# A change to a kernel

A Trainium2 kernel in raw Bass. Each change is traced through the code before it is run; then its result is given, and at the end why.

## The inputs

From the reference program:

~~~python
D_MODEL = 1024
BATCH = 1
SEQ = 512
DEPTH = 1
N_META = 16
BLOCK = 128
PAD = BLOCK - N_META
WINDOW = 128
A_HEADS = 8
A_KV_HEADS = 2
A_HEAD_DIM = 64
B_HEADS = 8
B_HEAD_DIM = 64
B_Q_RANK = 256
B_KV_RANK = 128
IDX_HEADS = 4
IDX_DIM = 64
TOPK_MAX = 256
N_BUCKETS = 32
MAX_DISTANCE = 128
TOTAL_HEADS = A_HEADS + B_HEADS
D_FF = -(-8 * D_MODEL // (3 * 256)) * 256
EPS = 1e-6
NEG = -1e30
IN_WIDTHS = (A_HEADS * A_HEAD_DIM, A_KV_HEADS * A_HEAD_DIM, A_KV_HEADS * A_HEAD_DIM,
             B_Q_RANK, B_KV_RANK, IDX_HEADS * IDX_DIM, IDX_DIM, IDX_HEADS, 2 * D_MODEL)
IN_SPLITS = tuple(sum(IN_WIDTHS[:i + 1]) for i in range(len(IN_WIDTHS) - 1))
D_IN = sum(IN_WIDTHS)
HEAD_DIM = 64
A_HEADS_2 = D_MODEL // 256
A_V_DIM = 2 * HEAD_DIM
A_WIDTH = A_HEADS_2 * A_V_DIM
B_HEADS_2 = D_MODEL // 128
B_KV_HEADS = max(1, B_HEADS_2 // 4)
B_GROUP = B_HEADS_2 // B_KV_HEADS
B_WIDTH = B_HEADS_2 * HEAD_DIM
D_FF_2 = -(-8 * D_MODEL // (3 * 256)) * 256
VA_W = A_WIDTH
def setup_inputs(seed=0):
    out = dict(first_inputs(seed))
    for name, value in second_inputs(seed + 1).items():
        if name != "x":
            out[name + "_2"] = value
    return out
def setup_inputs(seed=0):
    import zlib
    import numpy as np
    out = dict(_drawn_inputs(seed))
    spreads = {}
    factors = {'b_gates': 8.0,
     'q_norm_g': 8.0,
     'kv_norm_g': 4.826,
     'idx_k_ln_g': 3.27,
     'idx_k_ln_b': 5.704,
     'sinks': 8.0,
     'norm_mix_2': 3.536,
     'lambda_q1_2': 8.0,
     'lambda_k1_2': 3.091,
     'subln_gain_2': 6.679,
     'sink_logits_2': 64.0,
     'norm_ffn_2': 4.061,
     'norm_final_2': 8.052,
     'lambda_q2_2': 8.0,
     'lambda_k2_2': 8.0}
    for name, (base, spread) in spreads.items():
        noise = np.random.default_rng([zlib.crc32(name.encode()), seed]).standard_normal(out[name].shape)
        drawn = base * np.exp(spread * noise) if base else spread * noise
        out[name] = jnp.asarray(drawn.astype(out[name].dtype))
    for name, factor in factors.items():
        out[name] = (out[name] * factor).astype(out[name].dtype)
    return out
~~~

## The kernel

This version passes the check below. Parts that the changes do not touch are left out, as marked.

~~~python
from contextlib import ExitStack
import numpy as np
import concourse.bass as bass
from concourse import mybir
F32 = mybir.dt.float32
F32R = mybir.dt.float32r
BF16 = mybir.dt.bfloat16
I32 = mybir.dt.int32
ACT = mybir.ActivationFunctionType
ALU = mybir.AluOpType
AX_X = mybir.AxisListType.X
P = 128
D = 1024
KD = D // P
SEQ = 512
NB = SEQ // P
META = 16
NKEY = META + SEQ
MC = NB
FF = 2816
NFH = FF // P // 2
HD = 64
NH = 8
# ... lines 24 to 27 left out
BUCKETS = 32
QSCALE = HD ** -0.5
LAMBDA0 = 0.8 - 0.6
RSQRT_SEED = float(0x5F3759DF)
NEAR = 2 * P
LEN_A = NEAR + P - 1
LEN_B = NKEY + P - 1
# ... lines 35 to 59 left out
KC = {n: kc for n, _, kc, _ in PHASES}
# ... lines 61 to 70 left out
ROWS = [("attn_norm_g", KD), ("ffn_norm_g", KD), ("final_norm_g", KD), ("norm_mix_2", KD), ("norm_ffn_2", KD),
        ("norm_final_2", KD), ("b_gates", 2 * KD), ("q_norm_g", 2), ("subln_gain_2", 1)]
ROW = {}
NROWS = 0
for _n, _s in ROWS:
    ROW[_n] = NROWS
# ... lines 77 to 79 left out
class Tally:
    def __init__(self, eng, sem):
        self.eng, self.sem, self.n, self.off = eng, sem, 0, 0
    def link(self, ins):
        ins.then_inc(self.sem, 1)
        self.n += 1
        self.eng.wait_ge(self.sem, self.off + self.n)
# ... lines 87 to 113 left out
def build(nc, t, out):
    with ExitStack() as ctx:
        def sem(name):
            return ctx.enter_context(nc.semaphore(name))
# ... lines 118 to 120 left out
        def at(name, shape, offset, dt=F32):
            n = int(np.prod(shape[1:])) * size[dt]
            assert offset + n <= nc.sbuf_usable_end, (name, offset + n - nc.sbuf_usable_end)
            return nc.alloc_sbuf_tensor_at(name, shape, dt, offset=offset), -(-(offset + n) // 32) * 32
        def keep(name, shape, dt=F32):
            tensor, top[0] = at(name, shape, top[0], dt)
            return tensor
        hT = keep("hT", [P, KD, SEQ])
        stage = keep("stage", [P, 2, NFH * P])
# ... lines 130 to 133 left out
        ident = keep("ident", [P, P])
        identb = keep("identb", [P, P], BF16)
        ones = keep("ones", [P, P])
        gvec = keep("gvec", [P, NROWS])
        bhalf = keep("bhalf", [P, 2 * KD])
# ... lines 139 to 141 left out
        tab = keep("tab", [BUCKETS + 1, 2 * NH])
        wuv = keep("wuv", [P, NH * HD])
        wukT = keep("wukT", [P, 4, P])
        metaT = keep("metaT", [P, 2, KD, META])
# ... lines 146 to 149 left out
        st = keep("st", [P, 12, NH])
# ... lines 151 to 153 left out
        lam = keep("lam", [P, 4])
        neglam = keep("neglam", [P, 1])
        gate0 = top[0]
        gate = keep("gate", [P, 2 * KD, SEQ])
        xin, o = at("xin", [P, NB, D], gate0)
        metain, o = at("metain", [META, 2, D], o)
        junk, o = at("junk", [P, D], o)
        wuk, o = at("wuk", [P, NH * HD], o)
        rows, o = at("rows", [NROWS, P], o)
        lam4, o = at("lam4", [P, 4, HD], o)
        lamj, o = at("lamj", [P, HD], o)
        assert o <= top[0]
        hn0 = top[0]
        hn = keep("hn", [P, 2, KD, SEQ], F32R)
        oA, o = at("oA", [P, 2, 4, SEQ], hn0, F32R)
        oB, _ = at("oB", [P, 2, 4, SEQ], o, F32R)
        W3, o = at("W3", [P, 3, NKEY], o)
        PT, o = at("PT", [P, 2, (NB + 1) * P], o)
        lat, o = at("lat", [P, 2, P], o)
        assert o <= top[0]
        W6, o = at("W6", [P, 3, 2, NKEY], gate0)
# ... lines 175 to 180 stand in the diff
        biasB, o = at("biasB", [P, NH, NKEY], o)
        akT, o = at("akT", [P, NKEY], o)
        avn, o = at("avn", [P, NB + 1, P], o)
        cT, o = at("cT", [P, NKEY], o)
        cn, o = at("cn", [P, NB + 1, P], o)
        o1 = o
        bqT, o = at("bqT", [P, 2, SEQ], o)
        bqg, o = at("bqg", [P, 2, 2, SEQ], o, F32R)
        acc, o = at("acc", [P, NB, NKEY], o1)
# ... lines 190 to 199 left out
        on, o4 = at("on", [P, NB, SEQ], o2)
# ... lines 201 to 206 left out
        selm, _ = at("selm", [P, NB, NKEY], o, BF16)
        diag, o6 = at("diag", [P, NB, P], o)
        sq, o6 = at("sq", [P, SEQ], o6)
        sqacc, _ = at("sqacc", [P, 2, SEQ], tail)
        hotA, o5 = at("hotA", [BUCKETS + 1, LEN_A], tail)
        hotB, o5 = at("hotB", [BUCKETS + 1, LEN_B], o5)
        fA, o5 = at("fA", [NH, LEN_A], o5)
        assert o5 <= o
        fB, _ = at("fB", [NH, LEN_B], o1)
# ... lines 216 to 218 left out
        yw, _ = at("yw", [P, NB, SEQ], o)
# ... lines 220 to 229 left out
        yn, _ = at("yn", [P, NB, SEQ], tail)
        W3b, o = at("W3b", [P, 3, META + WIN2], ar0)
        PTb, o = at("PTb", [P, 2, WIN2 + P], o)
        mix, o = at("mix", [P, 2, KD, SEQ], ar0, F32R)
        mix32, _ = at("mix32", [P, 3, SEQ], o)
        hid, o = at("hid", [P, 2, NFH, SEQ], ar0, F32R)
        ft, o = at("ft", [P, 5, SEQ], o)
        assert o <= tail
        hgf, _ = at("hgf", [P, KD, SEQ], hn0)
        yout, _ = at("yout", [P, 2, D], gate0)
        psL = ctx.enter_context(nc.psum_tensor("psL", [P, 2, 512], F32))
        psS = ctx.enter_context(nc.psum_tensor("psS", [P, 4, 512], F32))
        def o_bank(i):
            return psS[:, 1, :] if i == 1 else psL[:, 1, :]
        psT = ctx.enter_context(nc.psum_tensor("psT", [P, 2, 512], F32))
        fA_dram = nc.dram_tensor("bias_by_distance_A", [NH, P, LEN_A + 1], F32).ap()
        fB_dram = nc.dram_tensor("bias_by_distance_B", [NH, P, LEN_B + 1], F32).ap()
        w_in = [sem(f"w_in{b}") for b in range(2)]
        hi = [sem(f"hi{b}") for b in range(2)]
        lo = [sem(f"lo{b}") for b in range(2)]
        mm = [sem(f"mm{b}") for b in range(2)]
# ... lines 251 to 258 stand in the diff
        diag_ok, bcast, R_ok, ssq_in, ssq_mm = [
            sem(n) for n in "diag_ok bcast R_ok ssq_in ssq_mm".split()]
        nat_t, nat_taken, nat_ok, key_t, key_taken, bqhi, bqlo = [
            sem(n) for n in "nat_t nat_taken nat_ok key_t key_taken bqhi bqlo".split()]
        lg_mm, lg_taken, lg_used = [sem(n) for n in "lg_mm lg_taken lg_used".split()]
        sel_ok, qabs_mm, qabs_ok = [sem(n) for n in "sel_ok qabs_mm qabs_ok".split()]
        th_ok = [sem(f"th_ok{b}") for b in range(2)]
        ph = {}
        for n in ("w1", "la", "df", "w2"):
            ph[n] = {k: sem(f"{n}_{k}") for k in "s neg p pt ptx pv lat o es on".split()}
        oT_mm, oT_taken, o_hi, o_lo = [sem(n) for n in "oT_mm oT_taken o_hi o_lo".split()]
        mix_ok, mix_hi, mix_lo, t_ok, hid_ok, hid_hi, hid_lo = [
            sem(n) for n in "mix_ok mix_hi mix_lo t_ok hid_ok hid_hi hid_lo".split()]
        h_sq, h_sq2, x2_sq, h_gain, hg_hi, hg_lo = [sem(n) for n in "h_sq h_sq2 x2_sq h_gain hg_hi hg_lo".split()]
        biasD_ok, biasW_ok, dist_ok, df_sum, y_sq, lam_e = [
            sem(n) for n in "biasD_ok biasW_ok dist_ok df_sum y_sq lam_e".split()]
        fin_gain, fin_t, fin_ok, fin_out = sem("fin_gain"), sem("fin_t"), sem("fin_ok"), [sem("fin_out0"), sem("fin_out1")]
        block = ctx.enter_context(nc.Block())
        def by_rows(w, k0=0, kc=None):
            v = w.rearrange("(k p) n -> p k n", p=P)
            return v if kc is None else v[:, k0:k0 + kc, :]
        win1, win2 = by_rows(t["w_in"][0]), by_rows(t["w_in_2"][0])
        @block.sync
        def _(sp):
            def load(name, i, b, src, col, piece=0, width=P):
                kc = KC[name]
                slot = stage[:, b, 0:kc * P].rearrange("p (k n) -> p k n", k=kc)
                if piece == 0 and not (name == "kv1" and isinstance(i, int) and i == 0):
                    sp.wait_ge(lo[b], PAIR0[name] + i)
# ... lines 288 to 297 stand in the diff
                load("iq1", 0, n, win1, 1152 + n * P)
            for n in range(4):
                for half in range(2):
                    load("aq1", n // 2, n % 2, win1, (n + 4 * half) * HD, half * HD, HD)
            for n in range(4):
                load("uq1", n // 2, n % 2, by_rows(t["w_uq"][0]), n * P)
            def layer_rest(l, win, gates_at, wa, wb, wo, wg, wu, wd):
                with sp.Fori(0, PAIRS[f"gates{l}"]) as i:
                    for b in range(2):
                        load(f"gates{l}", i, b, win, i * (2 * P) + (gates_at + b * P))
                with sp.Fori(0, PAIRS[f"br{l}"]) as i:
                    load(f"br{l}", i, 0, by_rows(wa), i * P)
                    load(f"br{l}", i, 1, by_rows(wb), i * P)
                with sp.Fori(0, PAIRS[f"out{l}"]) as i:
                    for b in range(2):
                        load(f"out{l}", i, b, by_rows(wo), i * (2 * P) + b * P)
                for half, ab in enumerate("ab"):
# ... lines 315 to 335 left out
            for n in range(NB):
                sp.wait_ge(fin_ok, 2 * n + 2)
                sp.dma_start(out[0, n * P:(n + 1) * P, :], yout[:, n % 2, :]).then_inc(fin_out[n % 2], 16)
            sp.wait_ge(fin_out[0], 32)
            sp.wait_ge(fin_out[1], 32)
        @block.gpsimd
        def _(pool):
# ... lines 343 to 349 left out
            for l, name in enumerate(("sinks", "sink_logits_2")):
                src = t[name]
                pool.dma_start(sinkb[:, l, :], bass.AP(tensor=src.tensor, offset=0, ap=[[0, P], [1, NH]])).then_inc(vec_in, 16)
            pool.dma_start(kvg[:], bass.AP(tensor=t["kv_norm_g"].tensor, offset=0, ap=[[0, P], [1, P]])).then_inc(vec_in, 16)
            for n, name in enumerate(("idx_k_ln_g", "idx_k_ln_b")):
                pool.dma_start(ikg[:, n, :], bass.AP(tensor=t[name].tensor, offset=0, ap=[[0, P], [1, HD]])).then_inc(vec_in, 16)
            for n, name in enumerate(("lambda_q1_2", "lambda_k1_2", "lambda_q2_2", "lambda_k2_2")):
                pool.dma_start(lam4[:, n, :], bass.AP(tensor=t[name].tensor, offset=0, ap=[[0, P], [1, HD]])).then_inc(lam_in, 16)
# ... lines 358 to 362 left out
            pool.wait_ge(fA_ok, 2)
# ... lines 364 to 369 left out
            def low(name, i, b):
                pool.wait_ge(hi[b], PAIR0[name] + i + 1)
                n = KC[name] * P
                pool.tensor_tensor(wl[:, b, 0:n], stage[:, b, 0:n], wh[:, b, 0:n].bitcast(F32), ALU.subtract).then_inc(lo[b], 1)
# ... lines 374 to 391 left out
                    pool.wait_ge(nat_t, 3)
                    pool.wait_ge(dist_ok, 3)
                    pool.memset(biasW[:, :, 0:META], 0.0)
                    pool.memset(biasW[:, :, META + WIN2:], 0.0)
                    for h in range(NH):
                        pool.tensor_scalar(biasW[:, h, META:META + WIN2], tmp[:, 0, 0:WIN2],
                                           -(2.0 ** -(h + 1.0)), None, ALU.mult).then_inc(biasW_ok, 1)
            lows("gates2")
            lows("br2")
# ... lines 401 to 416 stand in the diff
                    act.wait_ge(mm[b], PAIR0[name] + i)
                n = KC[name] * P
                act.activation(wh[:, b, 0:n], stage[:, b, 0:n], ACT.Copy).then_inc(hi[b], 1)
            def high_next(name, i, last):
                if not last:
                    high(name, i + 1, 0)
                elif AFTER[name]:
                    high(AFTER[name], 0, 0)
            def only_high(name):
                if PAIRS[name] == 2:
                    high(name, 0, 1)
                    high_next(name, 0, False)
                elif PAIRS[name] > 2:
                    with act.Fori(0, PAIRS[name] - 1) as i:
                        high(name, i, 1)
# ... lines 432 to 456 stand in the diff
            for k in range(2):
                g = ROW["q_norm_g"] + k
                act.activation(bqg[:, 0, k, :], bqT[:, k, :], ACT.Copy, scale=gvec[:, g:g + 1]).then_inc(bqhi, 1)
            only_high("uq1")
            for u in range(4 * NB):
                K = META + P * (u // 4 + 1)
                act.wait_ge(lg_mm, u + 1)
                if u >= 2:
                    act.wait_ge(lg_used, u - 1)
                src = psS[:, 2 * (u % 2):2 * (u % 2) + 2, :]
                if K > 512:
                    act.activation(relu[:, u % 2, :].rearrange("p (a b) -> p a b", a=2), src[:, :, 0:K // 2], ACT.Relu).then_inc(lg_taken, 1)
                else:
                    act.activation(relu[:, u % 2, 0:K], src[:, 0, 0:K], ACT.Relu).then_inc(lg_taken, 1)
            def gate_part(l, j):
                name, s = f"gates{l}", (j - 3) // 2
                if j >= 3 and j % 2 and s < 2 * KD:
# ... lines 474 to 476 left out
                    act.activation(gate[:, s, :], tmp[:, b, :], ACT.Tanh, bias=bias, scale=0.5).then_inc(th_ok[b], 1)
# ... lines 478 to 483 left out
            def softmax_unit(p, u, tile, col):
                act.wait_ge(p["neg"], u + 1)
                act.activation(tile, tile, ACT.Exp, bias=negm[:, col:col + 1],
                               accum_out=rsum[:, col:col + 1]).then_inc(p["p"], 1)
            def sink_part(p, l, i):
                act.wait_ge(p["es"], 2 * i + 1)
                act.activation(st[:, 3, :], st[:, 2, :], ACT.Exp).then_inc(p["es"], 1)
            def take_pt(p, u, chunks, dst):
# ... lines 492 to 497 left out
                act.activation(dst[:, 0:len(whole) * P], psT[:, 0, 0:len(whole) * P], ACT.Copy).then_inc(p["ptx"], 1)
            def heads_high(m, dst):
                for i in range(NB):
                    act.wait_ge(oT_taken, NB * m + i + 1)
                    act.activation(dst[:, 0, :, i * P:(i + 1) * P],
                                   tmp[:, i % 2, :].rearrange("p (c q) -> p c q", c=4), ACT.Copy).then_inc(o_hi, 1)
# ... lines 504 to 522 left out
            def branches(l):
                name, m0 = f"br{l}", (l - 1) * KD
                def pair(i, last):
# ... lines 526 to 529 left out
                    act.activation(mix[:, 0, bass.ds(i, 1), :], mix32[:, 2, :], ACT.Copy).then_inc(mix_hi, 1)
# ... lines 531 to 534 left out
            def squares_and_gain(name, norm, grow):
                def chunk(i, b):
                    act.wait_ge(ev[b], PAIR0[name] + i + 1)
                    act.wait_ge(h_sq2, 2 * i + (squares_cleared(norm) + b))
                    act.activation(sq[:], hT[:, bass.ds(2 * i + b, 1), :], ACT.Square).then_inc(h_sq, 1)
                    act.activation(hn[:, 0, bass.ds(2 * i + b, 1), :], hT[:, bass.ds(2 * i + b, 1), :], ACT.Copy,
                                   scale=gvec[:, bass.ds(2 * i + (grow + b), 1)]).then_inc(hg_hi, 1)
# ... lines 542 to 549 left out
            def swiglu(name, f0, early=0):
                def pair(i, last, early=False):
# ... lines 552 to 555 left out
                    act.activation(ft[:, 1, :], ft[:, 0, :], ACT.Tanh, scale=0.5).then_inc(t_ok, 1)
# ... lines 557 to 559 left out
                    act.activation(hid[:, 0, bass.ds(i, 1), :], ft[:, 4, :], ACT.Copy).then_inc(hid_hi, 1)
# ... lines 561 to 571 left out
            def chunk1(i, b):
                act.wait_ge(ev[b], PAIR0[name] + i + 1)
                act.wait_ge(h_sq2, 2 * i + (squares_cleared(1) + b))
                act.activation(sq[:], hT[:, bass.ds(2 * i + b, 1), :], ACT.Square).then_inc(h_sq, 1)
                act.wait_ge(h_gain, 2 * i + b + 1)
                act.activation(hn[:, 0, bass.ds(2 * i + b, 1), :], hT[:, bass.ds(2 * i + b, 1), :], ACT.Copy,
                               scale=gvec[:, bass.ds(2 * i + (ROW["norm_mix_2"] + b), 1)]).then_inc(hg_hi, 1)
# ... lines 579 to 596 left out
            for i in range(NB):
                act.wait_ge(y_sq, 2 * i)
                act.activation(sq[:], yn[:, i, :], ACT.Square).then_inc(y_sq, 1)
# ... lines 600 to 617 left out
            def chunk2(i, b):
                act.wait_ge(ev[b], PAIR0[name] + i + 1)
                act.wait_ge(h_sq2, 2 * i + (squares_cleared(3) + b))
                act.activation(sq[:], hT[:, bass.ds(2 * i + b, 1), :], ACT.Square).then_inc(h_sq, 1)
                act.activation(hgf[:, bass.ds(2 * i + b, 1), :], hT[:, bass.ds(2 * i + b, 1), :], ACT.Copy,
                               scale=gvec[:, bass.ds(2 * i + (ROW["norm_final_2"] + b), 1)]).then_inc(fin_gain, 1)
# ... lines 624 to 632 left out
        def _(v):
# ... lines 634 to 636 left out
            def low(name, i, b):
                if name in POOL_LOW:
                    return
                v.wait_ge(hi[b], PAIR0[name] + i + 1)
                n = KC[name] * P
                v.tensor_tensor(wl[:, b, 0:n], stage[:, b, 0:n], wh[:, b, 0:n].bitcast(F32), ALU.subtract).then_inc(lo[b], 1)
            def low_next(name, i, last):
                if not last:
                    low(name, i + 1, 0)
                elif AFTER[name]:
                    low(AFTER[name], 0, 0)
# ... lines 648 to 654 left out
            def rsqrt(x, y, n, parts=P):
                step, bits = rst[0:parts, 0:n], rsti[0:parts, 0:n]
                dv.link(v.tensor_scalar(bits, x.bitcast(I32), 1, None, ALU.logical_shift_right))
                dv.link(v.tensor_scalar(y.bitcast(I32), bits, -1.0, RSQRT_SEED, ALU.mult, ALU.add))
                for _ in range(3):
                    dv.link(v.scalar_tensor_tensor(out=step, in0=y, scalar=-0.5, in1=y, op0=ALU.mult, op1=ALU.mult))
                    dv.link(v.tensor_tensor(step, step, x, ALU.mult))
                    dv.link(v.scalar_tensor_tensor(out=y, in0=step, scalar=1.5, in1=y, op0=ALU.add, op1=ALU.mult))
            def diagonals(dst, r):
# ... lines 664 to 716 stand in the diff
                v.tensor_copy(dst[:, 0:META], psS[:, b, 0:META]).then_inc(ev[b], 1)
            def take_scaled(name, i, b, dst, by, scale=1.0):
                done(name, i, b)
# ... lines 720 to 729 stand in the diff
            low_next("bq1", 0, True)
            take_scaled("bq1", 0, 1, bqT[:, 1, :], R[:])
            v.wait_ge(ev[0], PAIR0["bq1"] + 1)
            v.wait_ge(ev[1], PAIR0["bq1"] + 1)
            dv.link(v.tensor_tensor(sq[:], bqT[:, 0, :], bqT[:, 0, :], ALU.mult))
            dv.link(v.tensor_tensor(tmp[:, 0, :], bqT[:, 1, :], bqT[:, 1, :], ALU.mult))
            v.tensor_tensor(sq[:], sq[:], tmp[:, 0, :], ALU.add).then_inc(ssq_in, 1)
            v.wait_ge(zeros, 1)
            v.wait_ge(nat_t, 1)
            for n, dst in enumerate((cn, ikn, avn)):
                dv.link(v.tensor_copy(dst[:, 0:NB, :], psS[:, n, :].rearrange("p (c f) -> p c f", c=NB)))
                ins = v.tensor_copy(dst[0:META, MC, :], psT[0:META, 0, n * P:(n + 1) * P])
            ins.then_inc(nat_taken, 1)
            v.wait_ge(nat_taken, 1)
            low("iq1", 0, 1)
# ... lines 745 to 757 left out
            v.wait_ge(vec_in, 80)
# ... lines 759 to 784 left out
            for k in range(2):
                g = ROW["q_norm_g"] + k
                v.scalar_tensor_tensor(out=bqg[:, 1, k, :], in0=bqT[:, k, :], scalar=gvec[:, g:g + 1], in1=bqg[:, 0, k, :].bitcast(F32),
                                       op0=ALU.mult, op1=ALU.subtract).then_inc(bqlo, 1)
# ... lines 789 to 794 left out
            v.tensor_copy(wukT[:], psS[:, 2, :].rearrange("p (c f) -> p c f", c=4)).then_inc(key_taken, 1)
            v.wait_ge(bcast, 2)
            v.tensor_copy(sq[:], psT[:, 1, :]).then_inc(R_ok, 1)
# ... lines 798 to 804 left out
            for u in range(4 * NB):
                i, h = divmod(u, 4)
                K = META + P * (i + 1)
# ... lines 808 to 810 left out
                v.scalar_tensor_tensor(out=acc[:, i, 0:K], in0=relu[:, u % 2, 0:K], scalar=iwn[:, i, h:h + 1],
                                       in1=acc[:, i, 0:K] if h else causal[:, NKEY - K:NKEY], op0=ALU.mult, op1=ALU.add).then_inc(lg_used, 1)
            v.wait_ge(lg_used, 4 * NB)
            def gate_part(l, j):
                if j >= 2 and j % 2 == 0 and (j - 2) // 2 < 2 * KD:
# ... lines 816 to 819 left out
                    v.tensor_tensor(tmp[:, b, :], psL[:, b, :], R[:], ALU.mult).then_inc(ev[b], 1)
            best = st[:, 9, :]
            ROUNDS = TOPK // 8
            def top_rounds(j):
                blk, n = divmod(j, ROUNDS // 2)
                K = META + P * (blk + 1)
# ... lines 826 to 830 left out
            def biased(p, u, tile, scores, bias, least, col):
                dv.link(v.tensor_tensor_reduce(out=tile, in0=scores, in1=bias, scale=1.0, scalar=least,
                                               op0=ALU.add, op1=ALU.max, accum_out=mx[:, col:col + 1]))
                v.tensor_scalar(negm[:, col:col + 1], mx[:, col:col + 1], -1.0, None, ALU.mult).then_inc(p["neg"], 1)
            def sink_sum(p, l, i):
                v.wait_ge(p["neg"], NH * (i + 1))
                v.tensor_tensor(st[:, 2, :], sinkb[:, l, :], negm[:, i * NH:(i + 1) * NH], ALU.add).then_inc(p["es"], 1)
            def sink_normed(p, i, dst):
# ... lines 839 to 842 left out
                v.tensor_tensor(dst[:, i, :].rearrange("p (h d) -> p h d", h=NH), psS[:, 2 * (i % 2) + 1, :].rearrange("p (h d) -> p h d", h=NH),
                                spread(st[:, 5, :], HD), ALU.mult).then_inc(p["on"], 1)
            def heads_low(m, dst, gain=None):
                for i in range(NB + 1):
                    if i < NB:
# ... lines 848 to 850 left out
                        if gain is None:
                            v.tensor_copy(tmp[:, i % 2, :], psS[:, i, :]).then_inc(oT_taken, 1)
                        else:
                            v.tensor_scalar(tmp[:, i % 2, :], psS[:, i, :], gain, 1.0 - LAMBDA0, ALU.mult, ALU.mult).then_inc(oT_taken, 1)
                    if i:
                        v.wait_ge(o_hi, NB * m + i)
                        c = slice((i - 1) * P, i * P)
                        v.tensor_tensor(dst[:, 1, :, c], tmp[:, (i - 1) % 2, :].rearrange("p (c q) -> p c q", c=4),
                                        dst[:, 0, :, c].bitcast(F32), ALU.subtract).then_inc(o_lo, 1)
# ... lines 860 to 862 left out
            for j in range(len(units) + 4):
                if j < len(units):
                    i, h, _, W, _ = units[j]
# ... lines 866 to 878 left out
            for h in range(NH):
                v.wait_ge(qabs_mm, h + 1)
                v.tensor_scalar(qabs[:, h, :], psL[:, h % 2, :], QSCALE, None, ALU.mult).then_inc(qabs_ok, 1)
            units = list(latent_units())
            p = ph["la"]
            for j in range(len(units) + 6):
                if j < len(units):
                    i, h, K, _ = units[j]
# ... lines 887 to 891 left out
                if j >= 5 and (j - 5) % NH == NH - 1:
# ... lines 893 to 896 left out
                    v.tensor_tensor(on[:, i, :].rearrange("p (h d) -> p h d", h=NH), o_bank(i).rearrange("p (h d) -> p h d", h=NH),
                                    spread(st[:, 5, :], HD), ALU.mult).then_inc(p["on"], 1)
                if 3 <= j < len(units) + 3:
# ... lines 900 to 903 left out
                    v.tensor_copy(lat[:, u % 2, :], psL[:, 0, 0:P]).then_inc(p["lat"], 1)
            heads_low(1, oB)
            def branches(l):
                name, m0 = f"br{l}", (l - 1) * KD
                def pair(i, last):
                    low(name, i, 1)
                    done(name, i, 0)
                    v.scalar_tensor_tensor(out=mix32[:, 0, :], in0=gate[:, bass.ds(i, 1), :], scalar=1.0, in1=psL[:, 0, :],
                                           op0=ALU.add, op1=ALU.mult).then_inc(ev[0], 1)
                    low_next(name, i, last)
                    done(name, i, 1)
                    v.scalar_tensor_tensor(out=mix32[:, 1, :], in0=gate[:, bass.ds(i + KD, 1), :], scalar=1.0, in1=psL[:, 1, :],
                                           op0=ALU.add, op1=ALU.mult).then_inc(ev[1], 1)
                    for b in range(2):
                        v.wait_ge(ev[b], PAIR0[name] + i + 1)
                    v.tensor_tensor(mix32[:, 2, :], mix32[:, 0, :], mix32[:, 1, :], ALU.add).then_inc(mix_ok, 1)
                    v.wait_ge(mix_hi, m0 + i + 1)
                    v.tensor_tensor(mix[:, 1, bass.ds(i, 1), :], mix32[:, 2, :], mix[:, 0, bass.ds(i, 1), :].bitcast(F32),
                                    ALU.subtract).then_inc(mix_lo, 1)
# ... lines 923 to 953 left out
            def swiglu(name, f0, head=None):
                def pair(i, last, head=None):
                    low(name, i, 1)
                    if head:
# ... lines 958 to 961 left out
                        v.tensor_copy(R[:], psT[:, 1, :]).then_inc(R_ok, 1)
                        v.wait_ge(R_ok, head[1])
                    done(name, i, 0)
                    v.tensor_tensor(ft[:, 0, :], psL[:, 0, :], R[:], ALU.mult).then_inc(ev[0], 1)
# ... lines 966 to 970 left out
                    v.tensor_tensor(ft[:, 3, :], psL[:, 1, :], R[:], ALU.mult).then_inc(ev[1], 1)
# ... lines 972 to 974 left out
                    v.tensor_tensor(hid[:, 1, bass.ds(i, 1), :], ft[:, 4, :], hid[:, 0, bass.ds(i, 1), :].bitcast(F32), ALU.subtract).then_inc(hid_lo, 1)
# ... lines 976 to 984 left out
            def add_down(name, i, b):
                done(name, i, b)
                n = bass.ds(2 * i + b, 1)
                v.tensor_tensor(hT[:, n, :], hT[:, n, :], psL[:, b, :], ALU.add).then_inc(ev[b], 1)
# ... lines 989 to 1000 left out
            def end_chunk(i, b):
# ... lines 1002 to 1009 left out
                v.tensor_tensor(sqacc[:, 1, :], sqacc[:, 1, :], tmp[:, 0, :], ALU.add).then_inc(x2_sq, 1)
# ... lines 1011 to 1036 left out
            v.tensor_copy(R[:], psT[:, 1, :]).then_inc(R_ok, 1)
# ... lines 1038 to 1053 left out
            v.tensor_tensor(tmp[:, 0, 0:WIN2], tmp[:, 0, 0:WIN2], dist[:, NEAR:NEAR + WIN2], ALU.add).then_inc(dist_ok, 1)
# ... lines 1055 to 1058 left out
            v.tensor_copy(van[0:META, MC, :], psT[0:META, 0, :]).then_inc(nat_taken, 1)
            v.wait_ge(nat_t, 3)
            v.tensor_copy(vbn[:, 0:NB, :], psS[:, 0, :].rearrange("p (c f) -> p c f", c=NB))
            v.tensor_copy(vbn[0:META, MC, :], psT[0:META, 1, 0:P]).then_inc(nat_taken, 1)
# ... lines 1063 to 1070 left out
            for j in range(16 + 4):
# ... lines 1072 to 1081 left out
                if 1 <= j < 17:
# ... lines 1083 to 1087 left out
                    v.scalar_tensor_tensor(out=W6[:, u % 3, 0, :], in0=W6[:, u % 3, 1, :], scalar=st[:, 6, 1:2], in1=W6[:, u % 3, 0, :],
                                           op0=ALU.mult, op1=ALU.add).then_inc(df_sum, 1)
                if j >= 4 and (j - 4) % 4 == 3:
# ... lines 1091 to 1093 left out
                    v.tensor_tensor(yn[:, i, :].rearrange("p (h d) -> p h d", h=4), psL[:, i % 2, :].rearrange("p (h d) -> p h d", h=4),
                                    spread(st[:, 7, 0:4], P), ALU.mult).then_inc(p["on"], 1)
            for i in range(NB):
                v.wait_ge(y_sq, 2 * i + 1)
                v.tensor_reduce(st[:, 8 + i // 2, 4 * (i % 2):4 * (i % 2) + 4], sq[:].rearrange("p (h d) -> p h d", h=4), AX_X, ALU.add).then_inc(y_sq, 1)
# ... lines 1099 to 1107 left out
            for j in range(len(units) + 5):
                if j < len(units):
                    i, h, _, n, _, _, b, _ = units[j]
                    W = n + META
# ... lines 1112 to 1140 left out
            for n in range(NB):
                if n >= 2:
                    v.wait_ge(fin_out[n % 2], 16)
                for half in range(2):
                    v.wait_ge(fin_t, 2 * n + half + 1)
                    v.tensor_scalar(yout[:, n % 2, half * 512:(half + 1) * 512], psS[:, 2 * (n % 2) + half, :], rs[:, n:n + 1], None,
                                    ALU.mult).then_inc(fin_ok, 1)
        @block.tensor
        def _(pe):
            def product(name, i, b, x, meta=None, made=None):
                pe.wait_ge(lo[b], PAIR0[name] + i + 1)
# ... lines 1152 to 1165 stand in the diff
                    product(name, first, 0, x, made=made)
                    product(name, first, 1, x)
                    first += 1
                if PAIRS[name] - first > 2:
                    with pe.Fori(first, PAIRS[name]) as i:
                        for b in range(2):
                            product(name, i, b, x, meta=meta)
                else:
                    for i in range(first, PAIRS[name]):
                        for b in range(2):
                            product(name, i, b, x, meta=meta)
            def sums(which, col):
                for n in range(NB):
                    ins = pe.matmul(psT[:, 1, col + n:col + n + 1], which[:, n * P:(n + 1) * P], ones[:, 0:1], start=True, stop=True)
                return ins
# ... lines 1181 to 1217 stand in the diff
                ins = pe.transpose(psT[0:META, 0, n * P:(n + 1) * P], src[:, 0:META], ident[:])
            ins.then_inc(nat_t, 1)
            products("iq1", hn)
            pe.wait_ge(ssq_in, 1)
            pe.wait_ge(R_ok, 1)
            sums(sq, 0).then_inc(ssq_mm, 1)
            products("aq1", hn)
            pe.wait_ge(nat_ok, 2)
            pe.wait_ge(nat_taken, 1)
            for n, src in enumerate((cn, ikn)):
                for c in range(NB):
                    pe.transpose(psS[:, n, c * P:(c + 1) * P], src[:, c, :], ident[:])
                pe.transpose(psT[:, 0, n * META:(n + 1) * META], src[0:META, MC, :], ident[0:META, 0:META])
            pe.wait_ge(wuk_in, 32)
            for c in range(4):
                ins = pe.transpose(psS[:, 2, c * P:(c + 1) * P], wuk[:, c * P:(c + 1) * P], ident[:])
# ... lines 1234 to 1239 left out
            for u in range(4 * NB):
                i, h = divmod(u, 4)
                K = META + P * (i + 1)
# ... lines 1243 to 1293 left out
            for j in range(len(units) + 3):
                if j < len(units):
                    i, h, k0, W, _ = units[j]
# ... lines 1297 to 1299 left out
                    pe.matmul(psS[:, 2 * (j % 2), 0:W], aqT[r, h % 4, i * P:(i + 1) * P], akT[r, k0:k0 + W], start=True, stop=True).then_inc(p["s"], 1)
# ... lines 1301 to 1321 left out
            for h in range(NH):
# ... lines 1323 to 1325 left out
                pe.matmul(psL[:, h % 2, :], wukT[r, h // 2, :], qT[r, h // 2, :], start=True, stop=True).then_inc(qabs_mm, 1)
# ... lines 1327 to 1331 left out
            for j in range(len(units) + 5):
                if j < len(units):
                    i, h, K, _ = units[j]
# ... lines 1335 to 1348 left out
                if j >= 4 and j - 4 < len(units):
# ... lines 1350 to 1354 left out
                    pe.matmul(o_bank(i)[:, h * HD:(h + 1) * HD], lat[:, u % 2, :], wuv[:, h * HD:(h + 1) * HD], start=True, stop=True).then_inc(p["o"], 1)
# ... lines 1356 to 1445 left out
            for j in range(len(units) + 4):
                if j < len(units):
                    i, h, lo_c, W, wcol, mcol, _, _ = units[j]
# ... lines 1449 to 1511 left out
~~~

## The check

Each version is built for the chip and then run in the instruction-level simulator with its race detector on. The run must end, and the outputs must be finite and agree with the reference within bounds. A version can fail by a data race, a semaphore race, a deadlock, NaN or inf, wrong values, a read of memory that it has not written, or a refusal by the build. The simulator fills memory that was never written with NaN and refuses most reads of bytes that still belong to an earlier tile.

## Change 1, to the kernel above

~~~diff
--- before.py
+++ after.py
@@ -175,6 +175,7 @@
         PT2, o = at("PT2", [P, 2, (NB + 1) * P], o)
         assert o <= hn0
         ar0 = top[0]
+        squares, _ = at("squares", [P, D], ar0)
         aqT, o = at("aqT", [P, 4, SEQ], ar0)
         biasA, o = at("biasA", [P, NH, NEAR], o)
         qabs, _ = at("qabs", [P, NH, SEQ], ar0)
@@ -251,8 +252,8 @@
         ev = [sem(f"ev{b}") for b in range(2)]
         dve_own = sem("dve_own")
         pool_own = sem("pool_own")
-        x_in, meta_in, rows_in, tab_in, vec_in, wuk_in, lam_in, lam_sum = [
-            sem(n) for n in "x_in meta_in rows_in tab_in vec_in wuk_in lam_in lam_sum".split()]
+        x_in, meta_in, g1_in, rows_in, tab_in, vec_in, wuk_in, lam_in, lam_sum = [
+            sem(n) for n in "x_in meta_in g1_in rows_in tab_in vec_in wuk_in lam_in lam_sum".split()]
         consts, zeros, gvec_t, gvec_ok, x_t, x_taken, xhi, xlo, x_sq, meta_sq, meta_ok, meta_t, metaT_ok = [
             sem(n) for n in "consts zeros gvec_t gvec_ok x_t x_taken xhi xlo x_sq meta_sq meta_ok meta_t metaT_ok".split()]
         f_mm, fA_ok, f_out, bias_in = [sem(n) for n in "f_mm fA_ok f_out bias_in".split()]
@@ -288,10 +289,23 @@
                     if name in ("kv1", "bq1", "kv2", "qa2"):
                         sp.wait_ge(mm[b], PAIR0[name] + i)
                 sp.dma_start(slot[:, :, piece:piece + width], src[:, :, bass.ds(col, width)]).then_inc(w_in[b], 16)
-            for n in range(NB):
-                sp.dma_start(xin[:, n, :], t["x"][0, n * P:(n + 1) * P, :]).then_inc(x_in, 16)
-            for n, col in enumerate((1024, 1408, 512, 640)):
-                load("kv1", n // 2, n % 2, win1, col)
+            kv_cols = (1024, 1408, 512, 640)
+            XQ = D // 4
+            for q in range(4):
+                sp.dma_start(xin[:, :, q * XQ:(q + 1) * XQ], t["x"][0].rearrange("(n p) d -> p n d", p=P)[:, :, q * XQ:(q + 1) * XQ]).then_inc(x_in, 16)
+                if q == 0:
+                    load("kv1", 0, 0, win1, kv_cols[0])
+            load("kv1", 0, 1, win1, kv_cols[1])
+            for name, n in ROWS[1:]:
+                src = t[name].rearrange("a (k p) -> (a k) p", p=P) if len(t[name].shape) == 2 else t[name].rearrange("(k p) -> k p", p=P)
+                sp.dma_start(rows[ROW[name]:ROW[name] + n, :], src).then_inc(rows_in, 16)
+            sp.dma_start(tab[0:BUCKETS, :], t["rel_bias"]).then_inc(tab_in, 16)
+            sp.dma_start(hotA[:], t["hot_a"]).then_inc(tab_in, 16)
+            sp.dma_start(hotB[:], t["hot_b"]).then_inc(tab_in, 16)
+            for n in range(2, 4):
+                load("kv1", 1, n % 2, win1, kv_cols[n])
+            sp.dma_start(wuk[:], t["w_uk"][0].rearrange("c h d -> c (h d)")).then_inc(wuk_in, 16)
+            sp.dma_start(wuv[:], t["w_uv"][0].rearrange("c h d -> c (h d)")).then_inc(wuk_in, 16)
             for n in range(2):
                 load("bq1", 0, n, win1, 768 + n * P)
             for n in range(2):
@@ -401,16 +415,9 @@
         @block.scalar
         def _(act):
             act.preload_act_table(ACT.Exp)
-            for name, n in ROWS:
-                src = t[name].rearrange("a (k p) -> (a k) p", p=P) if len(t[name].shape) == 2 else t[name].rearrange("(k p) -> k p", p=P)
-                act.dma_start(rows[ROW[name]:ROW[name] + n, :], src).then_inc(rows_in, 16)
-            act.dma_start(tab[0:BUCKETS, :], t["rel_bias"]).then_inc(tab_in, 16)
-            act.dma_start(hotA[:], t["hot_a"]).then_inc(tab_in, 16)
-            act.dma_start(hotB[:], t["hot_b"]).then_inc(tab_in, 16)
+            act.dma_start(rows[0:KD, :], t["attn_norm_g"].rearrange("a (k p) -> (a k) p", p=P)).then_inc(g1_in, 16)
             act.dma_start(metain[:, 0, :], t["meta_tokens"]).then_inc(meta_in, 16)
             act.dma_start(metain[:, 1, :], t["meta_tokens_2"]).then_inc(meta_in, 16)
-            act.dma_start(wuk[:], t["w_uk"][0].rearrange("c h d -> c (h d)")).then_inc(wuk_in, 16)
-            act.dma_start(wuv[:], t["w_uv"][0].rearrange("c h d -> c (h d)")).then_inc(wuk_in, 16)
             def high(name, i, b):
                 act.wait_ge(w_in[b], 16 * (LOAD0[name] + LOADS[name]) + i * (16 * LOADS[name]))
                 if not (name == "kv1" and isinstance(i, int) and i == 0):
@@ -432,25 +439,29 @@
                         high_next(name, i, False)
                 high(name, PAIRS[name] - 1, 1)
                 high_next(name, PAIRS[name] - 1, True)
-            act.wait_ge(x_in, 16 * NB)
-            for n in range(NB):
-                if n:
-                    act.wait_ge(x_sq, n)
-                act.activation(junk[:], xin[:, n, :], ACT.Square, accum_out=st[:, 0, n:n + 1]).then_inc(x_sq, 1)
             act.wait_ge(meta_in, 32)
-            act.wait_ge(x_sq, NB)
             for n in range(2):
                 if n:
                     act.wait_ge(meta_sq, n)
                 act.activation(junk[0:META, :], metain[:, n, :], ACT.Square, accum_out=st[0:META, 1, n:n + 1]).then_inc(meta_sq, 1)
-            act.wait_ge(lam_sum, 1)
-            act.activation(lam[:, 2:4], lam[:, 0:2], ACT.Exp).then_inc(lam_e, 1)
-            high("kv1", 0, 0)
-            act.wait_ge(gvec_ok, 1)
             for k in range(KD):
+                act.wait_ge(x_t, k + 1)
+                act.activation(hT[:, k, :], psS[:, k % 4, :], ACT.Copy).then_inc(x_taken, 1)
+                if k == 1:
+                    high("kv1", 0, 0)
+                if k == 0:
+                    act.wait_ge(gvec_ok, 1)
                 act.wait_ge(x_taken, k + 1)
                 g = ROW["attn_norm_g"] + k
                 act.activation(hn[:, 0, k, :], hT[:, k, :], ACT.Copy, scale=gvec[:, g:g + 1]).then_inc(xhi, 1)
+            act.wait_ge(meta_sq, 2)
+            act.wait_ge(x_in, 64)
+            for n in range(2):
+                if n:
+                    act.wait_ge(x_sq, n)
+                act.activation(junk[:], xin[:, n, :], ACT.Square, accum_out=st[:, 0, n:n + 1]).then_inc(x_sq, 1)
+            act.wait_ge(lam_sum, 1)
+            act.activation(lam[:, 2:4], lam[:, 0:2], ACT.Exp).then_inc(lam_e, 1)
             for name in ("kv1", "bq1", "iq1", "aq1"):
                 only_high(name)
             act.wait_ge(ssq_in, 1)
@@ -664,53 +675,62 @@
                 for n in range(NB):
                     ins = v.tensor_scalar(dst[:, n, :], ident[:], r[:, n:n + 1], None, ALU.mult)
                 return ins
+            def x_low(k):
+                g = ROW["attn_norm_g"] + k
+                v.wait_ge(xhi, k + 1)
+                v.scalar_tensor_tensor(out=hn[:, 1, k, :], in0=hT[:, k, :], scalar=gvec[:, g:g + 1],
+                                       in1=hn[:, 0, k, :].bitcast(F32), op0=ALU.mult, op1=ALU.subtract).then_inc(xlo, 1)
             v.wait_ge(gvec_t, 1)
-            v.tensor_copy(gvec[:], psT[:, 0, 0:NROWS]).then_inc(gvec_ok, 1)
+            v.tensor_copy(gvec[:, 0:KD], psT[:, 1, 0:KD]).then_inc(gvec_ok, 1)
             v.wait_ge(gvec_ok, 1)
-            b0 = ROW["b_gates"]
-            dv.link(v.tensor_scalar(bhalf[:], gvec[:, b0:b0 + 2 * KD], 0.5, None, ALU.mult))
-            v.wait_ge(lam_in, 64)
-            dv.link(v.tensor_tensor_reduce(out=lamj[:], in0=lam4[:, 0, :], in1=lam4[:, 1, :], scale=1.0, scalar=0.0,
-                                           op0=ALU.mult, op1=ALU.add, accum_out=lam[:, 0:1]))
-            v.tensor_tensor_reduce(out=lamj[:], in0=lam4[:, 2, :], in1=lam4[:, 3, :], scale=1.0, scalar=0.0,
-                                   op0=ALU.mult, op1=ALU.add, accum_out=lam[:, 1:2]).then_inc(lam_sum, 1)
-            v.wait_ge(f_mm, 1)
-            v.tensor_copy(fA[:], psL[0:NH, 0, 0:LEN_A]).then_inc(fA_ok, 1)
-            v.wait_ge(f_mm, 2)
-            v.tensor_copy(fB[:, 0:512], psL[0:NH, 1, :])
-            v.tensor_copy(fB[:, 512:LEN_B], psT[0:NH, 1, 0:LEN_B - 512]).then_inc(fA_ok, 1)
             v.wait_ge(meta_sq, 2)
             dv.link(v.tensor_scalar(st[0:META, 1, 2:4], st[0:META, 1, 0:2], 1.0 / D, EPS, ALU.mult, ALU.add))
             rsqrt(st[0:META, 1, 2:4], rs[0:META, 0:2], 2, META)
+            x_low(0)
+            low("kv1", 0, 0)
+            x_low(1)
             for n in range(2):
                 v.tensor_scalar(metain[:, n, :], metain[:, n, :], rs[0:META, n:n + 1], None, ALU.mult).then_inc(meta_ok, 1)
-            v.wait_ge(meta_ok, 2)
-            for k in range(KD + 1):
-                if k < KD:
-                    v.wait_ge(x_t, k + 1)
-                    v.tensor_copy(hT[:, k, :], psS[:, k % 4, :]).then_inc(x_taken, 1)
-                if k:
-                    g = ROW["attn_norm_g"] + k - 1
-                    v.wait_ge(xhi, k)
-                    v.scalar_tensor_tensor(out=hn[:, 1, k - 1, :], in0=hT[:, k - 1, :], scalar=gvec[:, g:g + 1],
-                                           in1=hn[:, 0, k - 1, :].bitcast(F32), op0=ALU.mult, op1=ALU.subtract).then_inc(xlo, 1)
+            for k in range(2, KD):
+                x_low(k)
+            v.wait_ge(gvec_t, 2)
+            v.tensor_copy(gvec[:, KD:], psT[:, 1, KD:NROWS]).then_inc(gvec_ok, 1)
+            v.wait_ge(gvec_ok, 2)
             v.wait_ge(meta_t, 1)
             for l, name in enumerate(("attn_norm_g", "norm_mix_2")):
                 ins = v.tensor_tensor(metaT[:, l, :, :], psT[:, 0, l * P:(l + 1) * P].rearrange("p (k m) -> p k m", k=KD),
                                       spread(gvec[:, ROW[name]:ROW[name] + KD], META), ALU.mult)
             ins.then_inc(metaT_ok, 1)
-            v.wait_ge(x_sq, NB)
+            v.wait_ge(lam_in, 64)
+            dv.link(v.tensor_tensor_reduce(out=lamj[:], in0=lam4[:, 0, :], in1=lam4[:, 1, :], scale=1.0, scalar=0.0,
+                                           op0=ALU.mult, op1=ALU.add, accum_out=lam[:, 0:1]))
+            dv.link(v.tensor_tensor_reduce(out=lamj[:], in0=lam4[:, 2, :], in1=lam4[:, 3, :], scale=1.0, scalar=0.0,
+                                           op0=ALU.mult, op1=ALU.add, accum_out=lam[:, 1:2]))
+            v.memset(lamj[:, 0:1], 0.0).then_inc(lam_sum, 1)
+            v.wait_ge(x_in, 64)
+            for n in range(2, NB):
+                dv.link(v.tensor_tensor_reduce(out=squares[:], in0=xin[:, n, :], in1=xin[:, n, :], scale=1.0, scalar=0.0,
+                                               op0=ALU.mult, op1=ALU.add, accum_out=st[:, 0, n:n + 1]))
+            v.wait_ge(x_sq, 2)
             dv.link(v.tensor_scalar(st[:, 0, 4:8], st[:, 0, 0:4], 1.0 / D, EPS, ALU.mult, ALU.add))
             rsqrt(st[:, 0, 4:8], rs[:, 0:4], 4)
             v.wait_ge(consts, 1)
             diagonals(diag, rs[:, 0:4]).then_inc(diag_ok, 1)
-            v.wait_ge(lam_e, 1)
-            dv.link(v.tensor_tensor(neglam[:], lam[:, 3:4], lam[:, 2:3], ALU.subtract))
-            dv.link(v.tensor_scalar(neglam[:], neglam[:], -LAMBDA0, None, ALU.add))
-            low("kv1", 0, 0)
+            low("kv1", 0, 1)
             v.wait_ge(bcast, 1)
             v.tensor_copy(R[:], psT[:, 1, :]).then_inc(R_ok, 1)
             v.wait_ge(R_ok, 1)
+            def start_rest():
+                b0 = ROW["b_gates"]
+                dv.link(v.tensor_scalar(bhalf[:], gvec[:, b0:b0 + 2 * KD], 0.5, None, ALU.mult))
+                v.wait_ge(f_mm, 1)
+                v.tensor_copy(fA[:], psS[0:NH, 2, 0:LEN_A]).then_inc(fA_ok, 1)
+                v.wait_ge(f_mm, 2)
+                v.tensor_copy(fB[:, 0:512], psS[0:NH, 3, :])
+                v.tensor_copy(fB[:, 512:LEN_B], psT[0:NH, 0, 0:LEN_B - 512]).then_inc(fA_ok, 1)
+                v.wait_ge(lam_e, 1)
+                dv.link(v.tensor_tensor(neglam[:], lam[:, 3:4], lam[:, 2:3], ALU.subtract))
+                dv.link(v.tensor_scalar(neglam[:], neglam[:], -LAMBDA0, None, ALU.add))
             def take_keys(name, i, b, dst):
                 done(name, i, b)
                 v.tensor_tensor(dst[:, META:NKEY], psL[:, b, :], R[:], ALU.mult)
@@ -720,10 +740,13 @@
                 v.scalar_tensor_tensor(out=dst, in0=psL[:, b, :], scalar=scale, in1=by, op0=ALU.mult, op1=ALU.mult).then_inc(ev[b], 1)
             keys = [bkvT[:], ikwT[:], akT[:], avT[:]]
             for i in range(2):
-                low("kv1", i, 1)
+                if i:
+                    low("kv1", i, 1)
                 take_keys("kv1", i, 0, keys[2 * i])
                 low_next("kv1", i, i == 1)
                 take_keys("kv1", i, 1, keys[2 * i + 1])
+                if i == 0:
+                    start_rest()
             v.wait_ge(f_out, 32)
             low("bq1", 0, 1)
             take_scaled("bq1", 0, 0, bqT[:, 0, :], R[:])
@@ -1152,14 +1175,16 @@
                 if not (name == "kv1" and isinstance(i, int) and i == 0):
                     pe.wait_ge(ev[b], PAIR0[name] + i)
                 kc = KC[name]
-                if meta is not None:
-                    for k in range(kc):
-                        pe.matmul(psS[:, b, 0:META], stage[:, b, k * P:(k + 1) * P], metaT[:, meta, k, :], start=k == 0, stop=k == kc - 1)
                 for k in range(kc):
                     if made:
                         pe.wait_ge(made[0], made[1] + k + 1)
                     for n, (w, part) in enumerate(((wh, 0), (wh, 1), (wl, 0))):
                         ins = pe.matmul(psL[:, b, :], w[:, b, k * P:(k + 1) * P], x[:, part, k, :], start=k + n == 0, stop=k == kc - 1 and n == 2)
+                if meta is not None:
+                    if name == "kv1":
+                        pe.wait_ge(metaT_ok, 1)
+                    for k in range(kc):
+                        ins = pe.matmul(psS[:, b, 0:META], stage[:, b, k * P:(k + 1) * P], metaT[:, meta, k, :], start=k == 0, stop=k == kc - 1)
                 ins.then_inc(mm[b], 1)
             def products(name, x, first=0, meta=None, made=None):
                 if made:
@@ -1181,37 +1206,38 @@
             def spread_rms(bank, d):
                 return pe.matmul(psT[:, bank, :], ones[:], d.rearrange("p n c -> p (n c)"), start=True, stop=True)
             pe.wait_ge(consts, 1)
-            pe.wait_ge(rows_in, 16 * len(ROWS))
-            pe.transpose(psT[:, 0, 0:NROWS], rows[:], ident[0:NROWS, 0:NROWS]).then_inc(gvec_t, 1)
-            pe.wait_ge(tab_in, 48)
-            pe.matmul(psL[0:NH, 0, 0:LEN_A], tab[:, 0:NH], hotA[:], start=True, stop=True).then_inc(f_mm, 1)
-            pe.matmul(psL[0:NH, 1, :], tab[:, NH:2 * NH], hotB[:, 0:512], start=True, stop=True)
-            pe.matmul(psT[0:NH, 1, 0:LEN_B - 512], tab[:, NH:2 * NH], hotB[:, 512:LEN_B], start=True, stop=True).then_inc(f_mm, 1)
-            pe.wait_ge(x_in, 16 * NB)
+            pe.wait_ge(g1_in, 16)
+            pe.transpose(psT[:, 1, 0:KD], rows[0:KD, :], ident[0:KD, 0:KD]).then_inc(gvec_t, 1)
             for k in range(KD):
+                if k % 2 == 0:
+                    pe.wait_ge(x_in, 16 * (k // 2 + 1))
                 if k >= 4:
                     pe.wait_ge(x_taken, k - 3)
                 for n in range(NB):
                     ins = pe.transpose(psS[:, k % 4, n * P:(n + 1) * P], xin[:, n, k * P:(k + 1) * P], ident[:])
                 ins.then_inc(x_t, 1)
-            pe.wait_ge(gvec_ok, 1)
             pe.wait_ge(meta_ok, 2)
             for l in range(2):
                 for k in range(KD):
                     c = l * P + k * META
                     ins = pe.transpose(psT[:, 0, c:c + META], metain[:, l, k * P:(k + 1) * P], ident[0:META, 0:META])
             ins.then_inc(meta_t, 1)
-            pe.wait_ge(fA_ok, 2)
+            pe.wait_ge(rows_in, 16 * (len(ROWS) - 1))
+            pe.wait_ge(gvec_ok, 1)
+            pe.transpose(psT[:, 1, 0:NROWS], rows[:], ident[0:NROWS, 0:NROWS]).then_inc(gvec_t, 1)
+            product("kv1", 0, 0, hn, meta=0, made=(xlo, 0))
             pe.wait_ge(diag_ok, 1)
             spread_rms(1, diag).then_inc(bcast, 1)
-            pe.wait_ge(metaT_ok, 1)
-            product("kv1", 0, 0, hn, meta=0, made=(xlo, 0))
             product("kv1", 0, 1, hn, meta=0)
+            pe.wait_ge(tab_in, 48)
+            pe.matmul(psS[0:NH, 2, 0:LEN_A], tab[:, 0:NH], hotA[:], start=True, stop=True).then_inc(f_mm, 1)
+            pe.matmul(psS[0:NH, 3, :], tab[:, NH:2 * NH], hotB[:, 0:512], start=True, stop=True)
+            pe.matmul(psT[0:NH, 0, 0:LEN_B - 512], tab[:, NH:2 * NH], hotB[:, 512:LEN_B], start=True, stop=True).then_inc(f_mm, 1)
             products("kv1", hn, first=1, meta=0)
             products("bq1", hn)
             pe.wait_ge(ev[1], PAIR0["kv1"] + 2)
             pe.wait_ge(ev[0], PAIR0["kv1"] + 2)
-            pe.wait_ge(metaT_ok, 1)
+            pe.wait_ge(fA_ok, 2)
             for n, src in enumerate((bkvT, ikwT, avT)):
                 for c in range(NB):
                     pe.transpose(psS[:, n, c * P:(c + 1) * P], src[:, META + c * P:META + (c + 1) * P], ident[:])
~~~

### Trace

1. The diff, hunk by hunk.
 - SBUF: `squares` [P, 1024] fp32 is added at `ar0`, where `aqT` starts.
 - Semaphores: `g1_in` is added.
 - Sync queue: `xin` now arrives as four column quarters, each adding 16 to `x_in`. The kv1 loads are interleaved, and `rows`, `tab`, `hotA`, `hotB`, `wuk` and `wuv` move here.
 - Scalar queue: it keeps `rows[0:KD]` (on `g1_in`) and the two `metain` loads.
 - Scalar compute: it evacuates `psS` to `hT`, then makes `hn` part 0, then squares two rows of `xin`.
 - Vector: the start is reordered, with `x_low`, `gvec` in two parts, squares for n=2,3, and `start_rest`.
 - `product`: the meta matmuls come last.
 - Tensor prologue: the first gain goes to `psT` bank 1. `x_in` is waited for in steps, `f_mm` targets `psS` banks 2 and 3 and `psT` bank 0, and `fA_ok` moves later.

2. `squares` is 4096 bytes and `aqT` is 4·512·4 = 8192 bytes, so `squares` lies inside `aqT`. Its writer is Vector, with `dv.link` after each write, so the n=3 write follows the n=2 completion. `aqT` belongs to the aq1 phase, which follows kv1, bq1 and iq1. `at` asserts only the space limit, and this buffer ends below `aqT`'s end. The operands are SBUF fp32, legal for Vector.

3. `x_in` on the issuing side. The loop issues q=0, then `load("kv1", 0, 0, ...)`, then q=1, 2, 3. For i=0 of kv1, `load` skips its `lo` wait, so nothing blocks the sync queue between the four quarters. All four DMAs, each [128, 4, 256], can be in flight together, and all add to the one `x_in`.

4. `x_in` on the waiting side. Tensor does `pe.wait_ge(x_in, 16 * (k // 2 + 1))` at even k: k=0 waits 16, k=2 waits 32, k=4 waits 48, k=6 waits 64. At k=0 the transposes read `xin[:, n, 0:128]`, which quarter 0 writes. Does a value of 16 mean that quarter 0 has landed? The Trainium skill's DMA page says each DMA's 16 is made of up to sixteen independent +1 posts. It warns that with two DMAs in flight on one semaphore, a stepped wait can be passed by the later one's early posts. For example, fifteen posts from quarter 0 and one from quarter 1 give 16 while one engine's partitions of quarter 0 are stale. The same page says completion is not FIFO per issuing engine, so the shared sync queue does not help.

5. Is anything else ordering quarter 0 before the k=0 transpose? Tensor's earlier waits are `consts` and `g1_in`, and neither follows `x_in`. So the wait for 16 can be met by increments of different DMAs. The waits for 32 (quarters 2 and 3 still open) and 48 (quarter 3 open) have the same fault. Only 64 is the total. The removed code waited `16 * NB` = 64, the total of its four loads.

6. Are the other new DMA waits totals? `g1_in` 16 comes from one DMA. `rows_in` waits 16·8 = 128 for the eight of `ROWS[1:]`. `tab_in` waits 48 for three and `meta_in` 32 for two. Scalar and Vector wait `x_in` 64. All of these are totals.

7. Is there a deadlock at the start? Tensor: `g1_in`, gain transpose (`gvec_t` 1), x transposes. Vector: `gvec_ok` 1, then `meta_sq` 2, which Scalar gives before its x loop. Scalar k=0: `x_t` 1, `x_taken` 1, `gvec_ok`, `xhi` 1. Vector `x_low(0)` then `low("kv1",0,0)` needs `hi[0]` 1, which Scalar gives at k=1 before `xhi` 2. Tensor at k=4 needs `x_taken` 1, and at k=7 it needs 4. `meta_ok` 2 comes after `x_low(1)`. `gvec_t` 2 is issued before the first product, and `metaT_ok` follows it on Vector, so the wait inside `product` can be met.

8. The sync queue waits `lo[0]` 1 and `mm[0]` 1 at the second kv1 pair. `mm[0]` needs the remaining `rows`, which the queue issued before that wait. `tab`, `hotA` and `hotB` are also issued earlier. No cycle arises there.

9. PSUM. The second gain transpose overwrites `psT` bank 1 after `gvec_ok` 1. `spread_rms(1, diag)` needs `diag_ok`, which Vector gives after `gvec_ok` 2. The meta product writes `psS` bank 0 after `xlo` 8, which implies `x_taken` 8. `f_mm` writes banks 2 and 3, last read at k=6,7, and `psT` bank 0, released by `metaT_ok`. Vector copies them in `start_rest`, and `fA_ok` 2 guards the later transposes into `psS`. The two `gvec` halves are disjoint columns, 0:8 and 8:67.

10. Vector and Scalar state. Scalar writes `st[:, 0, 0:2]` and Vector columns 2:4. The link and `x_sq` 2 cover both before the scaling. `rs` is rewritten after `meta_t` 1, which implies `meta_ok` 2, so the `metain` scalings have finished with it. `lam_sum` follows both linked reductions. Scalar reuses `junk` after `meta_sq` 2.

11. `hotA` and `hotB` now live past the first key writes, because `f_mm` follows the first kv1 pair. The placements of `bkvT` and `ikwT` are left out, so overlap there cannot be decided. `akT` and `avn` are placed in the chain after `biasB`.

12. Weighing. The fault found is the stepped wait on `x_in` with four unordered DMAs on one counter, met at Tensor's first x transpose. It concerns the semaphore itself, since different increments can satisfy 16. The unordered read of `xin` is its consequence and could be reported as a data race instead. The values may well come out right in a simulated order, so only the detector would object. The other places close, apart from the unseen key buffers. The forecast is a semaphore race on `x_in`.

Verdict before the run: it fails with a semaphore race (chance of passing: 12 in 100).

### Result

The version failed with a semaphore race.

~~~text
SemaphoreRace: PE (I-5399) waits for semaphore $112 x_in >= 16, which can be met by SP (I-150) (incremented it to 16) and also by SP (I-154) (incremented it to 64): on hardware the wait may pass after either.
~~~

## Trying a fix

Steps 4 and 5 found this fault: PE I-5399 is the k=0 wait for `x_in >= 16`, and SP I-150 and I-154 are likely quarter DMAs feeding that one counter. A separate semaphore per quarter keeps the early start. The waits for 32 and 48 need it too.

~~~diff
--- before.py
+++ after.py
@@ -253,6 +253,7 @@
         dve_own = sem("dve_own")
         pool_own = sem("pool_own")
-        x_in, meta_in, g1_in, rows_in, tab_in, vec_in, wuk_in, lam_in, lam_sum = [
-            sem(n) for n in "x_in meta_in g1_in rows_in tab_in vec_in wuk_in lam_in lam_sum".split()]
+        x_in = [sem(f"x_in{q}") for q in range(4)]
+        meta_in, g1_in, rows_in, tab_in, vec_in, wuk_in, lam_in, lam_sum = [
+            sem(n) for n in "meta_in g1_in rows_in tab_in vec_in wuk_in lam_in lam_sum".split()]
         consts, zeros, gvec_t, gvec_ok, x_t, x_taken, xhi, xlo, x_sq, meta_sq, meta_ok, meta_t, metaT_ok = [
             sem(n) for n in "consts zeros gvec_t gvec_ok x_t x_taken xhi xlo x_sq meta_sq meta_ok meta_t metaT_ok".split()]
@@ -293,5 +294,5 @@
             XQ = D // 4
             for q in range(4):
-                sp.dma_start(xin[:, :, q * XQ:(q + 1) * XQ], t["x"][0].rearrange("(n p) d -> p n d", p=P)[:, :, q * XQ:(q + 1) * XQ]).then_inc(x_in, 16)
+                sp.dma_start(xin[:, :, q * XQ:(q + 1) * XQ], t["x"][0].rearrange("(n p) d -> p n d", p=P)[:, :, q * XQ:(q + 1) * XQ]).then_inc(x_in[q], 16)
                 if q == 0:
                     load("kv1", 0, 0, win1, kv_cols[0])
@@ -456,5 +457,6 @@
                 act.activation(hn[:, 0, k, :], hT[:, k, :], ACT.Copy, scale=gvec[:, g:g + 1]).then_inc(xhi, 1)
             act.wait_ge(meta_sq, 2)
-            act.wait_ge(x_in, 64)
+            for q in range(4):
+                act.wait_ge(x_in[q], 16)
             for n in range(2):
                 if n:
@@ -708,5 +710,6 @@
                                            op0=ALU.mult, op1=ALU.add, accum_out=lam[:, 1:2]))
             v.memset(lamj[:, 0:1], 0.0).then_inc(lam_sum, 1)
-            v.wait_ge(x_in, 64)
+            for q in range(4):
+                v.wait_ge(x_in[q], 16)
             for n in range(2, NB):
                 dv.link(v.tensor_tensor_reduce(out=squares[:], in0=xin[:, n, :], in1=xin[:, n, :], scale=1.0, scalar=0.0,
@@ -1211,5 +1214,5 @@
             for k in range(KD):
                 if k % 2 == 0:
-                    pe.wait_ge(x_in, 16 * (k // 2 + 1))
+                    pe.wait_ge(x_in[k // 2], 16)
                 if k >= 4:
                     pe.wait_ge(x_taken, k - 3)
~~~

Each quarter now has one DMA and one semaphore, so 16 is the total and no other quarter can supply it. Tensor waits for the quarter holding columns k and k+1; Scalar and Vector wait for all four before reading whole rows. Three more semaphores are taken, probably within the limit. The remaining risks are a left-out use of `x_in` and an overlap of `hotA` or `hotB` with key buffers whose placement is unseen. Chance of passing: 80 in 100.

The patched version passed the check.

The run confirms that one semaphore per quarter cures the fault and that the three added semaphores fit; nothing was run on a chip. The quarters stay in flight together, and Tensor starts on the first, so no overlap is given up. The forecast's "columns k and k+1" are blocks of 128 columns. Its worries about a further use of `x_in` and about key buffers were guesses at left-out lines; the pass shows no failure from either.

## Why change 1 failed

When several DMAs add to one semaphore, an increment that a wait does not count is safe only when it is ordered after that wait or after the increments counted. The other quarters' increments had neither order, which makes each partial total ambiguous; the message, for the wait for 16, and the Trainium skill's DMA page bear this out. Before the change only the total was awaited, so no increment was left over. By that page a chip could be harmed too, since the transposes could read stale partitions of `xin` (not run).

The trace in hindsight. The forecast was right. Step 4 decided it, with step 3 showing that nothing holds the four DMAs apart and step 5 that no earlier Tensor wait orders quarter 0. The result settles step 12's doubt between a semaphore race and a data race: the semaphore is reported. Step 11 left the placements of `bkvT` and `ikwT` open; the patched version leaves `hotA`, `hotB` and their matmuls alone and passes, so the check found no fault there. The same holds for the orderings in steps 7 to 10, in the simulator only.

To carry over. When several DMAs add to one semaphore, as when one load is split so that a consumer can start early, check for each wait below the total whether every increment that it does not count is ordered after that wait or after the increments that it counts. Where one is not, wait for the total, give each piece its own semaphore, or order the later DMA after the earlier one's completion.
